# A change to a kernel

A Trainium2 kernel in raw Bass. Each change is traced through the code before it is run; then its result is given, and at the end why.

## The inputs

From the reference program:

~~~python
D_MODEL = 1024
BATCH = 1
SEQ = 1024
DEPTH = 1
DEC_BATCH = 1
DEC_SEQ = 1024
PAST_LEN = 128
HEAD_DIM = 64
HEADS_PER_GROUP = 4
ATTN_PATTERNS = ((128, 1), (512, 4), (2048, 16))
N_ATTN_HEADS = HEADS_PER_GROUP * len(ATTN_PATTERNS)
ATTN_WIDTH = N_ATTN_HEADS * HEAD_DIM
ATTN_OUT_WIDTH = HEADS_PER_GROUP * HEAD_DIM
ROPE_DIM = HEAD_DIM // 4
ROPE_THETA = 500000.0
POOL_WINDOWS = (2, 4, 8, 16)
POOL_WIDTH = D_MODEL // 2
POOL_GROUP = POOL_WIDTH // len(POOL_WINDOWS)
IN_WIDTH = POOL_WIDTH + 3 * ATTN_WIDTH
D_FF = -(-8 * D_MODEL // (3 * 256)) * 256
BLOCK_Q = 64
NORM_EPS = 1e-6
kernel_name = "gated_pool_dilated_attn_encoder"
_drawn_inputs = setup_inputs
def setup_inputs(seed: int = 0) -> dict:
    key = jax.random.key(seed)
    ks = jax.random.split(key, 18)
    f32 = jnp.float32
    def dense(k, shape, fan_in):
        return jax.random.normal(k, shape, f32) * (fan_in ** -0.5)
    def gain(k, shape):
        return 1.0 + 0.05 * jax.random.normal(k, shape, f32)
    return {
        "x_prompt": jax.random.normal(ks[0], (BATCH, SEQ, D_MODEL), f32),
        "x_sample": jax.random.normal(ks[1], (DEC_BATCH, DEC_SEQ, D_MODEL), f32),
        "norm_mix": gain(ks[2], (DEPTH, D_MODEL)),
        "w_in": dense(ks[3], (DEPTH, D_MODEL, IN_WIDTH), D_MODEL),
        "pool_maps": dense(ks[4], (DEPTH, len(POOL_WINDOWS), POOL_GROUP, POOL_GROUP), POOL_GROUP),
        "pool_scale": gain(ks[5], (DEPTH, POOL_WIDTH)),
        "w_up_pool": dense(ks[6], (DEPTH, POOL_WIDTH, D_MODEL), POOL_WIDTH),
        "w_up_attn": dense(ks[7], (DEPTH, ATTN_OUT_WIDTH, D_MODEL), ATTN_OUT_WIDTH),
        "w_gate": dense(ks[8], (DEPTH, D_MODEL, 2 * D_MODEL), D_MODEL),
        "b_gate": 0.02 * jax.random.normal(ks[9], (DEPTH, 2 * D_MODEL), f32),
        "w_out": dense(ks[10], (DEPTH, D_MODEL, D_MODEL), D_MODEL),
        "norm_ffn": gain(ks[11], (DEPTH, D_MODEL)),
        "w_ffn_gate": dense(ks[12], (DEPTH, D_MODEL, D_FF), D_MODEL),
        "w_ffn_up": dense(ks[13], (DEPTH, D_MODEL, D_FF), D_MODEL),
        "w_ffn_down": dense(ks[14], (DEPTH, D_FF, D_MODEL), D_FF),
        "norm_final": gain(ks[15], (D_MODEL,)),
    }
def setup_inputs(seed=0):
    import zlib
    import numpy as np
    out = dict(_drawn_inputs(seed))
    spreads = {}
    factors = {'b_gate': 8.0}
    for name, (base, spread) in spreads.items():
        noise = np.random.default_rng([zlib.crc32(name.encode()), seed]).standard_normal(out[name].shape)
        drawn = base * np.exp(spread * noise) if base else spread * noise
        out[name] = __import__('jax').numpy.asarray(drawn.astype(out[name].dtype))
    for name, factor in factors.items():
        out[name] = (out[name] * factor).astype(out[name].dtype)
    return out
~~~

## The kernel

This version passes the check below. Parts that the changes do not touch are left out, as marked.

~~~python
from contextlib import ExitStack
import numpy as np
import concourse.bass as bass
from concourse import mybir
F32 = mybir.dt.float32
F32R = mybir.dt.float32r
ALU = mybir.AluOpType
ACT = mybir.ActivationFunctionType
AX_X = mybir.AxisListType.X
P = 128
SEQS, T, D = 2, 1024, 1024
KD = D // P
TT = T // P
H2 = 512
HEAD, HPG, GROUPS = 64, 4, 3
DIL = (1, 4, 8)
RADIUS = 64
AW = HEAD * HPG * GROUPS
PW = 512
POOL_GROUPS = 4
FF = 2816
FF_TILES = FF // P
EPS = 1e-6
ROPE_HALF, THETA = 8, 500000.0
REC = 2 * HEAD + 4
UNITS = 2 * TT
BIG = 3.0e38
CREDIT = {"bank_full": 3, "w_ready": 1, "p_ready": 1, "y_sum": 1, "y_ready": 2, "x_added": 8,
          "fin_ready": 8, "out_stored0": 16, "out_stored1": 16}
N_V = (11, 8, 8)
PER_SEQ = {
    "ss_ready": 24, "std_ready": 24, "xn_ready": 16, "hhi_ready": 32, "h_ready": 32,
# ... lines 33 to 35 left out
    "a_read": 16, "b_read": 16, "sig_ready": 76, "y_sum": 60, "yhi_ready": 60, "y_ready": 60,
    "x_added": 240, "fin_ready": 8, "bias_ready": 8,
}
DMA_SEMS = {"tab_in": 3, "gmix_in": 1, "gffn_in": 1, "gfin_in": 1}
DMA_SEMS.update({f"x_in{t}": 2 for t in range(TT)})
DMA_SEMS.update({"rec_in0": 4, "rec_in1": 4})
DMA_SEMS.update({f"o_stored{n}": 12 for n in range(4)})
DMA_SEMS.update({"out_stored0": 4, "out_stored1": 4})
PER_SEQ.update(DMA_SEMS)
def due(name, s, n):
    step = 16 if name in DMA_SEMS else 1
    return s * (PER_SEQ[name] * step) + (CREDIT.get(name, 0) + n * step)
def v_tokens(g):
    if g:
        return [P * j for j in range(TT)]
    return [64 + P * j for j in range(7)] + [0, 128, 768, 896]
def window(g, b):
    if g == 0:
        if b == 0:
            return 0, 256, (7, 8), 1
        if b == TT - 1:
            return T - 256, 256, (9, 10), 2
        return P * b - 64, 256, (b - 1, b), 0
    if g == 1:
        r = b // 2
        return 256 * r, 256, (2 * r, 2 * r + 1), 1 + b % 2
    return P * b, P, (b,), 3
def phase_steps(g):
    if g == GROUPS - 1:
        return [(("u", j), k) for j in reversed(range(8)) for k in range(KD)]
    tiles = [(("proj", g + 1, j), k) for j in range(8) for k in range(KD)]
    values = [(("proj", g + 1, 8 + v), k) for v in range(N_V[g + 1]) for k in range(KD)]
    steps, tiles = tiles[:2 * KD], tiles[2 * KD:]
    for n in range(len(tiles) // 4):
        steps += tiles[4 * n:4 * n + 4] + values[3 * n:3 * n + 3]
    return steps + values[len(tiles) // 4 * 3:]
def cut(g):
    steps = phase_steps(g)
    n_parts = 3 * UNITS if g < GROUPS - 1 else 3 * (UNITS - 2)
    cost = [1 if job[0] == "proj" and job[2] >= 8 else 2 for job, _ in steps]
    total, parts, at_time = sum(cost), [[] for _ in range(3 * UNITS)], 0
    for step, c in zip(steps, cost):
        parts[at_time * n_parts // total].append(step)
        at_time += c
    return parts
PARTS = [p for g in range(GROUPS) for p in cut(g)] + [[], [], []]
def done(first, last):
    return [job for p in PARTS[max(first, 0):last + 1] for job, k in p if k == KD - 1]
LAST = (GROUPS - 1) * UNITS
POOL_DVE = {LAST + 4: [("add", 3, 0, 1)], LAST + 5: [("add", 3, 2, 3)], LAST + 6: [("mean", 3)],
# ... lines 86 to 88 left out
POOL_ACT = {LAST + 7: 3, LAST + 11: 2, LAST + 14: 1}
MIX_ORDER = (1, 3, 2, 0)
# ... lines 91 to 93 left out
class Plan:
    def __init__(self):
        self.fills = [0] * 8
        self.job, self.before = {}, {}
# ... lines 98 to 120 left out
        self.gate0, self.gate_before = list(self.fills), list(self.reader)
# ... lines 122 to 124 left out
        self.ffn0, self.ffn_before = list(self.fills), list(self.reader)
        self.total = [n + FFN_STEPS * FFN_FILLS for n in self.fills]
    def norm(self, which):
        for t in range(TT):
            for half in range(2):
                self.take((f"n{which}", t, half), 2 * (t % 4) + half, "h_ready",
                          16 * (which - 1) + 2 * t + half + 1)
    def mix(self, j):
        self.take(("mix", j), 2 + j % 2, "mix_read", 2 * (3 - j // 2) + j % 2 + 1)
    def proj(self, g, j):
        bank = j % 2 if j < 8 or g and j >= 14 else 2 + j % 2
        if j < 8:
            self.take(("proj", g, j), bank, "rope_read", 8 * g + j + 1)
        else:
            self.take(("proj", g, j), bank, "v_ready", sum(N_V[:g]) + j - 8 + 1)
    def take(self, name, bank, sem, count):
        self.fills[bank] += 1
        self.job[name] = (bank, self.fills[bank])
        self.before[name] = self.reader[bank]
        self.reader[bank] = (sem, count)
GATE_STEPS, GATE_FILLS = 4, 4
GATE_FIRST, GATE_NEXT = ("a", "b", "up", "up", "a", "b"), ("up", "a", "b", "up", "a", "b")
GATE_BANK = {"up": 0, "a": 4, "b": 6}
FFN_STEPS, FFN_FILLS = FF_TILES // 2, 3
PLAN = Plan()
CHUNKS = []
# ... lines 151 to 156 left out
F_PROJ, F_GATE, F_FFN = sum(c[0] == 0 for c in CHUNKS), 3, 2
D_PROJ = sum(c[0] == 2 for c in CHUNKS)
F_TOTAL = F_PROJ + F_GATE * GATE_STEPS + F_FFN * FFN_STEPS
D_TOTAL = D_PROJ + GATE_STEPS + FFN_STEPS
RAW_PROJ = len(CHUNKS) // 2
DVE_STEPS = 129
RAW_TOTAL = RAW_PROJ + 5 * GATE_STEPS + 3 * FFN_STEPS
def order(g, j):
    if g == 0 and j < 4:
        return j % 2, j // 2
    return j // 2, j % 2
class Chain:
    def __init__(self, eng, sem):
        self.eng, self.sem, self.base, self.n = eng, sem, 0, 0
    def link(self, ins):
        self.n += 1
        ins.then_inc(self.sem, 1)
        self.eng.wait_ge(self.sem, self.base + self.n)
    def enter(self, i, per):
        saved = (self.base, self.n)
        self.base, self.n = self.base + self.n + i * per, 0
        return saved
    def leave(self, saved, steps, per):
        assert self.n == per, ("steps in the loop", self.n, per)
        self.base, self.n = saved[0], saved[1] + steps * per
def encoder(nc, x, w_in, maps, w_up_pool, w_up_attn, w_gate, w_out, w_fg, w_fu, w_fd,
# ... lines 183 to 185 left out
    with ctx:
        def sem(name):
            return ctx.enter_context(nc.semaphore(name))
        base = 16512
        def at(name, offset, shape, dt=F32):
            return nc.alloc_sbuf_tensor_at(name, [P] + shape, dt, offset=base + offset)
        h_hi, h_lo = at("h_hi", 0, [KD, T], F32R), at("h_lo", 32768, [KD, T], F32R)
        SLOT = 65536
# ... lines 194 to 196 left out
        XR = SLOT + 40960
        X = at("X", XR, [TT, D])
        qk = [at("qk_even", XR, [4, T]), at("qk_odd", XR + 16384, [4, T])]
        U = at("U", XR + 16384, [POOL_GROUPS, T + 16])
        YR = XR + 32768
# ... lines 202 to 206 left out
        MR = YR + 16384
        V = [at("V_even", MR, [11, 256]), at("V_odd", MR + 11264, [8, 256])]
# ... lines 209 to 216 left out
        mix_hi, mix_lo = at("mix_hi", MR, [4, T], F32R), at("mix_lo", MR + 16384, [4, T], F32R)
        m_hi, m_lo = at("m_hi", MR + 32768, [2, T], F32R), at("m_lo", MR + 40960, [2, T], F32R)
        squares, xn = at("squares", MR, [D]), at("xn", MR + 4096, [2, D])
        gain = at("gain", MR + 12288, [D])
        fin, g_fin = at("fin", MR + 16384, [2, D]), at("g_fin", MR + 24576, [D])
        SR = MR + 49152
        act_t = at("act_t", SR, [3, H2])
        off = [SR + 6144]
        def small(name, shape):
            n = int(np.prod(shape)) * 4
            o = off[0]
            off[0] = o + (n + 31) // 32 * 32
            return at(name, o, shape)
# ... lines 230 to 232 left out
        ss, std, rstd, mx = small("ss", [2]), small("std", [2]), small("rstd", [2]), small("mx", [2])
# ... lines 234 to 236 left out
        ps = ctx.enter_context(nc.psum_tensor("ps", [P, 8, H2], F32))
# ... lines 238 to 242 left out
        sems = {name: sem(name) for name in PER_SEQ}
        (ss_ready, std_ready, xn_ready, hhi_ready, h_ready, rope_read, qk_ready, v_ready, s_read,
         negmax_ready, p_ready, pt_ready, o_ready, u_ready, pooled_ready, pool_hi_ready, pool_ready, mix_read,
         mix_hi_ready, mixed_ready, diff_ready, weight_ready, merged, mhi_ready, mT_ready, a_read, b_read, sig_ready, y_sum, yhi_ready,
         y_ready, x_added, fin_ready, bias_ready, tab_in, gmix_in, gffn_in, gfin_in) = (
            sems[name] for name in PER_SEQ if not name[-1].isdigit())
        x_in = [sems[f"x_in{t}"] for t in range(TT)]
        rec_in = [sems[f"rec_in{t}"] for t in range(2)]
        o_stored = [sems[f"o_stored{t}"] for t in range(4)]
        out_stored = [sems[f"out_stored{t}"] for t in range(2)]
        def filled(s, b, n):
            return s * PLAN.total[b] + (CREDIT["bank_full"] + n)
        def split_by(s, slot, n):
            return s * (F_TOTAL if slot < 2 else D_TOTAL) + (CREDIT["w_ready"] + n)
        x_t = x.rearrange("s (t p) d -> s t p d", p=P)
        out_t = out.rearrange("s (t p) d -> s t p d", p=P)
        block = ctx.enter_context(nc.Block())
        @block.sync
        def _(sp):
            def cols(w):
                return w.rearrange("(k p) c -> p k c", p=P)
# ... lines 264 to 268 left out
            def r3(r, n):
                return raw[r][:, 0:n * P].rearrange("p (k c) -> p k c", c=P)
            def raws_free(s, i, r):
                cols_split = sp.snap(s * F_TOTAL + (i * F_GATE + (F_PROJ + 1)))
                rows_split = sp.snap(s * D_TOTAL + (i + (D_PROJ + 1)))
                sp.wait_ge(w_ready[r], cols_split)
                sp.wait_ge(w_ready[2 + r], rows_split)
            def load_x(s, tiles):
                for t in tiles:
                    sp.wait_ge(fin_ready, due("fin_ready", s, t + 1 - TT))
                    sp.dma_start(X[:, t, :], x_t[s, t]).then_inc(x_in[t], 16)
            def gate_chunks(s, i, kinds):
                for n, kind in enumerate(kinds):
                    j, r = n // 3, n % 2
                    if n < 2:
                        raws_free(s, i, r)
                    else:
                        sp.wait_ge(w_ready[r], split_by(s, r, i * F_GATE + (F_PROJ + n // 2)))
                    if kind == "up":
                        col = bass.ds(i * 256 + P * j, P)
                        sp.dma_start(r3(r, 4), upp_c[:, :, col]).then_inc(raw_in[r], 16)
                        sp.dma_start(raw[r][:, 4 * P:6 * P].rearrange("p (k c) -> p k c", c=P),
                                     upa_c[:, :, col]).then_inc(raw_in[r], 16)
                    else:
                        col = bass.ds(i * 256 + (P * j + (D if kind == "b" else 0)), P)
                        sp.dma_start(r3(r, 8), w_gate_c[:, :, col]).then_inc(raw_in[r], 16)
                    if n == 1 and kinds is GATE_FIRST:
                        for q in range(4):
                            stored = sp.snap(due(f"o_stored{q}", s, 12))
                            sp.wait_ge(o_stored[q], stored)
                        for t in range(TT):
                            sp.dma_start(rec[t // 4][:, t % 4, :, :],
                                         scratch[:, t * P:(t + 1) * P, :].rearrange("q t c -> t q c")
                                         ).then_inc(rec_in[t // 4], 16)
                for j in range(2):
                    sp.wait_ge(w_ready[j], split_by(s, j, i * F_GATE + (F_PROJ + 3)))
                    sp.dma_start(raw[j][:, :], w_out_r[i * 2 + j]).then_inc(raw_in[j], 16)
            with sp.Fori(0, SEQS) as s:
                done = [0] * 4
                load_x(s, [0])
                sp.dma_start(gain[:, :], norm_mix.partition_broadcast(P)).then_inc(gmix_in, 16)
                load_x(s, range(1, 4))
                for c, (slot, what, _) in enumerate(CHUNKS):
                    r, kind = c % 2, what[0]
                    if c == 2:
                        load_x(s, range(4, TT))
                        for dst, src in ((rope_sb[:, :, :], rope), (masks_sb[:, :, :], masks), (diag_sb[:, :], diag)):
                            sp.dma_start(dst, src).then_inc(tab_in, 16)
                    if c < 2:
                        sp.wait_ge(w_ready[2 + c], split_by(s, 2 + c, 0))
                    else:
                        before = CHUNKS[c - 2][0]
                        sp.wait_ge(w_ready[before], split_by(s, before, done[before]))
                    done[slot] += 1
                    if kind == "u":
# ... lines 324 to 330 left out
                    else:
                        at_c = PW + (AW if kind == "k" else 0) + 256 * what[1] + P * what[2]
                        src, dst = w_in_c[:, :, at_c:at_c + P], r3(r, 8)
                    sp.dma_start(dst, src).then_inc(raw_in[r], 16)
                gate_chunks(s, 0, GATE_FIRST)
                with sp.Fori(1, GATE_STEPS) as i:
                    gate_chunks(s, i, GATE_NEXT)
                f0 = F_PROJ + GATE_STEPS * F_GATE
                with sp.Fori(0, FFN_STEPS) as i:
                    for j in range(2):
                        col = bass.ds(i * 256 + P * j, P)
                        for k, w in enumerate((fg_c, fu_c)):
                            if j == 0:
                                sp.wait_ge(w_ready[2 + k], s * D_TOTAL + i + (1 + D_PROJ + GATE_STEPS))
                            else:
                                sp.wait_ge(w_ready[k], split_by(s, k, f0 + i * F_FFN + 1))
                            sp.dma_start(r3(k, 8), w[:, :, col]).then_inc(raw_in[k], 16)
                    for j in range(2):
                        sp.wait_ge(w_ready[j], split_by(s, j, f0 + i * F_FFN + 2))
                        sp.dma_start(raw[j][:, :], w_fd_r[i * 2 + j]).then_inc(raw_in[j], 16)
        @block.gpsimd
        def _(pool):
# ... lines 353 to 357 left out
            def split(s, r, n_raw, slot, width=D):
                pool.wait_ge(raw_in[r], (s * RAW_TOTAL + n_raw) * 16)
                chain.link(nc.gpsimd.tensor_tensor(w_hi[slot][:, 0:width], raw[r][:, 0:width],
                                                   zero[:, :].broadcast_to([P, width]), ALU.add))
                nc.gpsimd.tensor_tensor(w_lo[slot][:, 0:width], raw[r][:, 0:width],
                                        w_hi[slot][:, 0:width].bitcast(F32), ALU.subtract
                                        ).then_inc(w_ready[slot], 1)
            def gate_splits(s, i, kinds):
                def gate_use(b, n):
                    pool.wait_ge(bank_full[b], filled(s, b, i * GATE_FILLS + (PLAN.gate0[b] + n)))
                def used(job):
                    b, n = PLAN.job[job]
                    pool.wait_ge(bank_full[b], filled(s, b, n))
# ... lines 371 to 392 left out
            SPLITS = len(CHUNKS) + 8 * GATE_STEPS + 6 * FFN_STEPS
# ... lines 394 to 412 left out
                    def ffn_use(b, n):
                        pool.wait_ge(bank_full[b], filled(s, b, PLAN.ffn0[b] + i * FFN_FILLS + n))
# ... lines 415 to 430 left out
        def _(pe):
# ... lines 432 to 434 left out
            def col_job(bank, slot, half, ks, first, last, rhs=(h_hi, h_lo), w0=0):
                o = ps[:, bank, :]
                for k in ks:
                    wh = w_hi[slot][:, (w0 + k) * P:(w0 + k + 1) * P]
                    wl = w_lo[slot][:, (w0 + k) * P:(w0 + k + 1) * P]
                    rh, rl = (r[:, k, half * H2:(half + 1) * H2] for r in rhs)
                    nc.tensor.matmul(o, wh, rh, start=(k == first), stop=False)
                    nc.tensor.matmul(o, wh, rl, start=False, stop=False)
                    ins = nc.tensor.matmul(o, wl, rh, start=False, stop=(k == last))
                if ks[-1] == last:
                    ins.then_inc(bank_full[bank], 1)
            def perm(hx, k, g, first):
                d, n = DIL[g], T // DIL[g]
                return hx[:, k, :].rearrange("p (i r) -> p r i", r=d)[:, first // n, first % n:first % n + P]
# ... lines 449 to 483 left out
            def projections(s, part):
                for job, k in PARTS[part]:
                    if job[0] == "mix":
                        mix_job(s, job[1])
                    else:
                        proj_steps(s, job, [k])
# ... lines 490 to 505 left out
            def norm_transposes(s, which, tiles):
                for t in tiles:
                    pe.wait_ge(xn_ready, due("xn_ready", s, 8 * (which - 1) + t + 1))
                    for half in range(2):
                        b = PLAN.job[f"n{which}", t, half][0]
                        reader, n = PLAN.before[f"n{which}", t, half]
                        pe.wait_ge(sems[reader], due(reader, s, n))
                        for k in range(4):
                            c = (4 * half + k) * P
                            ins = nc.tensor.transpose(ps[:, b, k * P:(k + 1) * P], xn[:, t % 2, c:c + P],
                                                      ident_sb[:, :])
                        ins.then_inc(bank_full[b], 1)
# ... lines 518 to 584 left out
            def merged_transposes(s):
                for batch in range(2):
                    pe.wait_ge(merged, due("merged", s, batch + 1))
                    for pair in range(2):
                        job = ("mt", 2 * batch + pair)
                        b = PLAN.job[job][0]
                        reader, n = PLAN.before[job]
                        pe.wait_ge(sems[reader], due(reader, s, n))
                        for t in range(4):
                            ins = nc.tensor.transpose(ps[:, b, t * P:(t + 1) * P],
                                                      rec[batch][:, t, pair, 0:2 * HEAD], ident_sb[:, :])
                        ins.then_inc(bank_full[b], 1)
            def gate_step(s, i, kinds):
# ... lines 598 to 601 left out
                    def bank_read(b, name, count):
                        if j == 1:
                            pe.wait_ge(sems[name], due(name, s, count))
                        elif first:
                            reader, before = PLAN.gate_before[b]
                            pe.wait_ge(sems[reader], due(reader, s, before))
                        else:
                            pe.wait_ge(x_added, due("x_added", s, i * 16 + (b + 1 - 8)))
# ... lines 610 to 633 left out
                row_step(s, i + (D_PROJ + 1), i * 4, i * 16, reader)
            def ffn_step(s, i, first):
                for j in range(2):
                    jobs = [(c, half) for c in range(2) for half in range(2)]
                    if first and j == 0:
                        jobs = [(0, 0), (1, 0), (0, 1), (1, 1)]
                    for n, (c, half) in enumerate(jobs):
# ... lines 641 to 643 left out
                        if first:
# ... lines 645 to 651 left out
                            else:
                                pe.wait_ge(sems[reader], due(reader, s, before))
                                pe.wait_ge(h_ready, due("h_ready", s, 32))
                        else:
                            pe.wait_ge(x_added, due("x_added", s, i * 16 + (16 * GATE_STEPS + b + 1 - 8)))
                        if first and j == 0 and half == 0:
                            col_job(b, c, half, range(4), 0, KD - 1)
# ... lines 659 to 693 left out
        @block.scalar
        def _(act):
            act.sem_inc(p_ready, CREDIT["p_ready"])
            for n in range(2):
                act.sem_inc(out_stored[n], CREDIT[f"out_stored{n}"])
            for dst, src in ((ident_sb[:, :], ident), (p_scale[:, :], pool_scale), (b_g[:, :], b_gate),
                             (edge_sb[:, :, :], edge)):
                act.dma_start(dst, src).then_inc(const_in, 16)
            act.wait_ge(eps_set, 1)
            act.wait_ge(const_in, 16 * 4)
            def stats(s, n, t):
                nc.scalar.activation(squares[:, :], X[:, t, :], ACT.Square, accum_out=ss[:, t % 2:t % 2 + 1]
                                     ).then_inc(ss_ready, 1)
                act.wait_ge(ss_ready, due("ss_ready", s, n))
                nc.scalar.activation(std[:, t % 2:t % 2 + 1], ss[:, t % 2:t % 2 + 1], ACT.Sqrt,
                                     bias=eps[:, :], scale=1.0 / D).then_inc(std_ready, 1)
            def round_h(s, which, t):
                for half in range(2):
                    b, n = PLAN.job[f"n{which}", t, half]
                    act.wait_ge(bank_full[b], filled(s, b, n))
                    nc.scalar.copy(h_hi[:, 4 * half:4 * half + 4, t * P:(t + 1) * P],
                                   ps[:, b, :].rearrange("p (k q) -> p k q", q=P)).then_inc(hhi_ready, 1)
            def evict_v(s, g, v):
                b, n = PLAN.job["proj", g, 8 + v]
                act.wait_ge(bank_full[b], filled(s, b, n))
                nc.scalar.copy(V[g % 2][:, v, :], ps[:, b, 0:256]).then_inc(v_ready, 1)
            def exp_unit(s, unit):
                u = unit
                wid = window(unit // UNITS, unit % TT)[1]
                act.wait_ge(negmax_ready, due("negmax_ready", s, unit + 1))
                for h in range(2):
                    ins = nc.scalar.activation(prob[:, u % 2, h, 0:wid], masked[:, h, 0:wid], ACT.Exp,
                                               bias=o_st[:, u % 4, 2 * HEAD + h:2 * HEAD + h + 1],
                                               scale=HEAD ** -0.5,
                                               accum_out=o_st[:, u % 4, 2 * HEAD + 2 + h:2 * HEAD + 3 + h])
                ins.then_inc(p_ready, 1)
            def evict_probs(s, unit):
                wid = window(unit // UNITS, unit % TT)[1]
                b, n = PLAN.job["pt", unit]
                act.wait_ge(bank_full[b], filled(s, b, n))
                nc.scalar.copy(probT[:, 0:2 * wid // P, :],
                               ps[:, b, 0:2 * wid].rearrange("p (n q) -> p n q", q=P)
                               ).then_inc(pt_ready, 1)
            def evict_unit(s, unit):
                g, u = unit // UNITS, unit % UNITS
                b, n = PLAN.job["o", unit]
                act.wait_ge(bank_full[b], filled(s, b, n))
                nc.scalar.copy(o_st[:, u % 4, 0:2 * HEAD], ps[:, b, 0:2 * HEAD]).then_inc(o_ready, 1)
                act.wait_ge(o_ready, due("o_ready", s, unit + 1))
                pair, qb = u // TT, u % TT
                by_res = scratch[2 * g + pair].rearrange("(i r) c -> r i c", r=DIL[g])
                n = T // DIL[g] // P
                act.dma_start(by_res[qb // n, (qb % n) * P:(qb % n + 1) * P, :], o_st[:, u % 4, :]
                              ).then_inc(o_stored[u % 4], 16)
            def evict_mix(s, j):
                g, half = j // 2, j % 2
                b, n = PLAN.job["mix", j]
                act.wait_ge(bank_full[b], filled(s, b, n))
                nc.scalar.activation(U[:, g, 8 + half * H2:8 + (half + 1) * H2], ps[:, b, :], ACT.Identity,
                                     scale=p_scale[:, g:g + 1]).then_inc(mix_read, 1)
            def round_pooled(s, g):
                act.wait_ge(pooled_ready, due("pooled_ready", s, POOL_GROUPS - g))
                nc.scalar.copy(pool_hi[:, :], pooled[:, :]).then_inc(pool_hi_ready, 1)
            with act.Fori(0, SEQS) as s:
                for t in range(TT + 1):
                    if t < TT:
                        act.wait_ge(x_in[t], due(f"x_in{t}", s, 1))
                        stats(s, t + 1, t)
                    if t:
                        round_h(s, 1, t - 1)
                for n in range(2):
                    act.wait_ge(out_stored[n], due(f"out_stored{n}", s, 0))
                for v in range(N_V[0]):
                    evict_v(s, 0, v)
                for unit in range(GROUPS * UNITS + 1):
# ... lines 769 to 788 left out
                def round_mix(g):
                    act.wait_ge(mix_read, due("mix_read", s, 6 if g == MIX_ORDER[0] else 8))
                    nc.scalar.copy(mix_hi[:, g, :], U[:, g, 8:8 + T]).then_inc(mix_hi_ready, 1)
# ... lines 792 to 806 left out
                for t in range(TT):
                    act.dma_start(X[:, t, :], x_t[s, t]).then_inc(x_in[t], 16)
                with act.Fori(0, GATE_STEPS) as i:
                    for j in range(2):
                        f = i * 2 + j
                        nc.scalar.copy(b_now[:, :], b_g[:, :].rearrange("p (g f) -> p f g", g=2)[:, bass.ds(f, 1), :]
                                       .rearrange("p a g -> p (a g)")).then_inc(bias_ready, 1)
                        act.wait_ge(bias_ready, due("bias_ready", s, f + 1))
                        for half in range(2):
                            act.wait_ge(bank_full[4 + half], filled(s, 4 + half, i * GATE_FILLS + (PLAN.gate0[4 + half] + j + 1)))
                            act.wait_ge(y_ready, due("y_ready", s, f * 2 + (half - 1)))
                            nc.scalar.activation(act_t[:, half, :], ps[:, 4 + half, :], ACT.Sigmoid,
                                                 bias=b_now[:, 0:1]).then_inc(sig_ready, 1)
                        for half in range(2):
                            act.wait_ge(bank_full[6 + half], filled(s, 6 + half, i * GATE_FILLS + (PLAN.gate0[6 + half] + j + 1)))
                            act.wait_ge(y_sum, due("y_sum", s, f * 2 + half))
                            nc.scalar.activation(act_t[:, 2, :], ps[:, 6 + half, :], ACT.Sigmoid,
                                                 bias=b_now[:, 1:2]).then_inc(sig_ready, 1)
                            act.wait_ge(y_sum, due("y_sum", s, f * 2 + (half + 1)))
                            nc.scalar.copy(y_hi[j][:, half * H2:(half + 1) * H2], act_t[:, half, :]
                                           ).then_inc(yhi_ready, 1)
                act.dma_start(gain[:, :], norm_ffn.partition_broadcast(P)).then_inc(gffn_in, 16)
                for t in range(TT + 1):
                    if t < TT:
                        act.wait_ge(x_added, due("x_added", s, 16 * GATE_STEPS - 16 + 2 * (t + 1)))
                        if t == 0:
                            act.dma_start(g_fin[:, :], norm_final.partition_broadcast(P)
                                          ).then_inc(gfin_in, 16)
                        stats(s, TT + t + 1, t)
                    if t:
                        round_h(s, 2, t - 1)
                with act.Fori(0, FFN_STEPS) as i:
                    for j in range(2):
                        n = i * 4 + (16 + 2 * j)
                        for half in range(2):
                            act.wait_ge(bank_full[4 * j + half], filled(s, 4 * j + half, i * FFN_FILLS + (PLAN.ffn0[4 * j + half] + 1)))
                            act.wait_ge(y_ready, due("y_ready", s, n + (half - 1)))
                            nc.scalar.activation(act_t[:, half, :], ps[:, 4 * j + half, :], ACT.Silu
                                                 ).then_inc(sig_ready, 1)
# ... lines 846 to 849 left out
                for t in range(TT + 1):
                    if t < TT:
                        act.wait_ge(x_added, due("x_added", s, PER_SEQ["x_added"] - 16 + 2 * (t + 1)))
                        stats(s, 2 * TT + t + 1, t)
                    if t:
                        act.wait_ge(fin_ready, due("fin_ready", s, t))
                        act.dma_start(out_t[s, t - 1], fin[:, (t - 1) % 2, :]).then_inc(out_stored[(t - 1) % 2], 16)
            for n in range(2):
                act.wait_ge(out_stored[n], due(f"out_stored{n}", SEQS, 0))
        @block.vector
        def _(dve):
            dve.sem_inc(y_sum, CREDIT["y_sum"])
            dve.sem_inc(y_ready, CREDIT["y_ready"])
            dve.sem_inc(x_added, CREDIT["x_added"])
            dve.sem_inc(fin_ready, CREDIT["fin_ready"])
            nc.vector.memset(eps[:, :], EPS).then_inc(eps_set, 1)
            dve.wait_ge(const_in, 16 * 4)
            chain = Chain(dve, dve_chain)
            V_ = nc.vector
            def rsqrt(s, n, t):
                dve.wait_ge(std_ready, due("std_ready", s, n))
                chain.link(V_.reciprocal(rstd[:, t % 2:t % 2 + 1], std[:, t % 2:t % 2 + 1]))
            def norm(s, which):
                for t in range(TT + 1):
                    if t < TT:
                        rsqrt(s, 8 * (which - 1) + t + 1, t)
                        V_.scalar_tensor_tensor(out=xn[:, t % 2, :], in0=X[:, t, :], scalar=rstd[:, t % 2:t % 2 + 1],
                                                in1=gain[:, :], op0=ALU.mult, op1=ALU.mult).then_inc(xn_ready, 1)
                    if t:
                        v = t - 1
                        for half in range(2):
                            b = PLAN.job[f"n{which}", v, half][0]
                            dve.wait_ge(hhi_ready, due("hhi_ready", s, 16 * (which - 1) + 2 * v + half + 1))
                            at_h = (slice(None), slice(4 * half, 4 * half + 4), slice(v * P, (v + 1) * P))
                            V_.tensor_tensor(h_lo[at_h], ps[:, b, :].rearrange("p (k q) -> p k q", q=P),
                                             h_hi[at_h].bitcast(F32), ALU.subtract).then_inc(h_ready, 1)
            partner = [i + 8 if i < 8 else i - 8 if i < 16 else i for i in range(32)]
            def rope_job(s, g, j):
                tile, half = order(g, j)
                if j:
                    dve.wait_ge(qk_ready, due("qk_ready", s, 8 * g + j))
                b, n = PLAN.job["proj", g, j]
                dve.wait_ge(bank_full[b], filled(s, b, n))
                tok = slice(half * H2, (half + 1) * H2)
                V_.tensor_tensor(r_c[:, :], ps[:, b, :], rope_sb[:, 0, tok], ALU.mult)
                chain.link(V_.stream_shuffle(r_sh[:, :], ps[:, b, :], partner))
                V_.tensor_tensor(r_s[:, :], r_sh[:, :], rope_sb[:, 1, tok], ALU.mult).then_inc(rope_read, 1)
                dve.wait_ge(rope_read, due("rope_read", s, 8 * g + j + 1))
                d = DIL[g]
                n = H2 // d
                V_.tensor_tensor(qk[g % 2][:, tile, :].rearrange("p (r i) -> p r i", r=d)[:, :, half * n:(half + 1) * n],
                                 r_c[:, :].rearrange("p (i r) -> p r i", r=d),
                                 r_s[:, :].rearrange("p (i r) -> p r i", r=d), ALU.add
                                 ).then_inc(qk_ready, 1)
            def softmax_unit(s, unit):
# ... lines 905 to 918 left out
                V_.tensor_scalar(o_st[:, n % 4, 2 * HEAD:2 * HEAD + 2], mx[:, :], -HEAD ** -0.5, None, ALU.mult
                                 ).then_inc(negmax_ready, 1)
            def pool_stage(s, what, g, first=0, last=0):
                n_before = POOL_GROUPS - g
                w, a = 2 << g, 8 - (1 << g)
# ... lines 924 to 946 left out
                def heads(a):
                    return a.rearrange("p (t q h) -> p t q h", q=2, h=2)
# ... lines 949 to 970 left out
                total = r[:, :, 0:2, 0:2 * HEAD]
                chain.link(V_.tensor_tensor(total, total, r[:, :, 2:4, 0:2 * HEAD], ALU.add))
                V_.tensor_tensor(total, total, r[:, :, 4:6, 0:2 * HEAD], ALU.add).then_inc(merged, 1)
            def add_rows(s, i, fills0, fills_step, first):
                for idx in range(16):
                    b, t, n = idx % 8, idx // 2, idx % 2
                    dve.wait_ge(bank_full[b], filled(s, b, i * fills_step + (fills0[b] + first + idx // 8 + 1)))
                    xs = X[:, t, n * H2:(n + 1) * H2]
                    V_.tensor_tensor(xs, xs, ps[:, b, :], ALU.add).then_inc(x_added, 1)
            def y_low(s, j, half, n):
                dve.wait_ge(yhi_ready, due("yhi_ready", s, n))
                tok = slice(half * H2, (half + 1) * H2)
                V_.tensor_tensor(y_lo[j][:, tok], act_t[:, half, :], y_hi[j][:, tok].bitcast(F32), ALU.subtract
                                 ).then_inc(y_ready, 1)
            with dve.Fori(0, SEQS) as s:
                saved = chain.enter(s, DVE_STEPS)
                dve.wait_ge(gmix_in, due("gmix_in", s, 1))
                norm(s, 1)
                dve.wait_ge(tab_in, due("tab_in", s, 3))
                for j in range(8):
                    rope_job(s, 0, j)
                for unit in range(GROUPS * UNITS):
                    softmax_unit(s, unit)
# ... lines 994 to 1003 left out
                def merged_low(j):
                    dve.wait_ge(mhi_ready, due("mhi_ready", s, j + 1))
                    tok = slice((j // 2) * H2, (j // 2 + 1) * H2)
                    V_.tensor_tensor(m_lo[:, j % 2, tok], ps[:, j, :], m_hi[:, j % 2, tok].bitcast(F32),
                                     ALU.subtract).then_inc(mT_ready, 1)
# ... lines 1009 to 1012 left out
                with dve.Fori(0, GATE_STEPS) as i:
                    for j in range(2):
                        f = i * 2 + j
                        for half in range(2):
                            dve.wait_ge(sig_ready, due("sig_ready", s, f * 4 + (half + 1)))
                            dve.wait_ge(bank_full[half], filled(s, half, i * GATE_FILLS + (PLAN.gate0[half] + j + 1)))
                            a = act_t[:, half, :]
                            V_.tensor_tensor(a, a, ps[:, half, :], ALU.mult).then_inc(a_read, 1)
                        for half in range(2):
                            dve.wait_ge(sig_ready, due("sig_ready", s, f * 4 + (half + 3)))
                            b = 2 + half
                            dve.wait_ge(bank_full[b], filled(s, b, i * GATE_FILLS + (PLAN.gate0[b] + j + 1)))
                            c = act_t[:, 2, :]
                            V_.tensor_tensor(c, c, ps[:, 2 + half, :], ALU.mult).then_inc(b_read, 1)
                            dve.wait_ge(b_read, due("b_read", s, f * 2 + (half + 1)))
                            a = act_t[:, half, :]
                            V_.tensor_tensor(a, a, c, ALU.add).then_inc(y_sum, 1)
                            y_low(s, j, half, f * 2 + (half + 1))
                    for t in range(TT):
                        dve.wait_ge(x_in[t], due(f"x_in{t}", s, 2))
                    add_rows(s, i, PLAN.gate0, GATE_FILLS, 2)
                dve.wait_ge(gffn_in, due("gffn_in", s, 1))
                norm(s, 2)
                with dve.Fori(0, FFN_STEPS) as i:
                    for j in range(2):
                        for half in range(2):
                            b = 4 * j + 2 + half
                            dve.wait_ge(sig_ready, due("sig_ready", s, i * 4 + (32 + 2 * j + half + 1)))
                            dve.wait_ge(bank_full[b], filled(s, b, i * FFN_FILLS + (PLAN.ffn0[b] + 1)))
                            a = act_t[:, half, :]
                            V_.tensor_tensor(a, a, ps[:, b, :], ALU.mult).then_inc(y_sum, 1)
                        for half in range(2):
                            y_low(s, j, half, i * 4 + (16 + 2 * j + half + 1))
                    add_rows(s, i, PLAN.ffn0, FFN_FILLS, 1)
                dve.wait_ge(gfin_in, due("gfin_in", s, 1))
                for t in range(TT):
                    if t >= 2:
                        dve.wait_ge(out_stored[t % 2], due(f"out_stored{t % 2}", s, t // 2))
                    rsqrt(s, 16 + t + 1, t)
                    V_.scalar_tensor_tensor(out=fin[:, t % 2, :], in0=X[:, t, :], scalar=rstd[:, t % 2:t % 2 + 1],
                                            in1=g_fin[:, :], op0=ALU.mult, op1=ALU.mult
                                            ).then_inc(fin_ready, 1)
                chain.leave(saved, SEQS, DVE_STEPS)
def constants():
    inv = (THETA ** (-np.arange(ROPE_HALF, dtype=np.float32) / ROPE_HALF)).astype(np.float32)
    ang = np.arange(T, dtype=np.float32)[:, None] * inv[None, :]
    cos, sin = np.cos(ang.astype(np.float64)).T, np.sin(ang.astype(np.float64)).T
    rope = np.zeros((P, 2, T), np.float32)
    rope[:, 0] = 1.0
    for h in range(2):
        a, b = HEAD * h, HEAD * h + ROPE_HALF
        rope[a:b, 0], rope[b:b + ROPE_HALF, 0] = cos, cos
        rope[a:b, 1], rope[b:b + ROPE_HALF, 1] = -sin, sin
    q, k = np.arange(P)[:, None], np.arange(256)[None, :]
    masks = np.stack([np.where(np.abs(k - o - q) <= RADIUS, 0.0, -BIG) for o in (64, 0, 128)], 1)
    kk = np.arange(P)[None, :]
    diag = np.where(q % 2 == kk % 2, 0.0, -BIG)
    edge = np.ones((P, POOL_GROUPS, 16), np.float32)
    for g in range(POOL_GROUPS):
        w = 2 << g
        for c in range(16):
            i = c if c < 8 else T - 16 + c
            edge[:, g, c] = w / (min(i + w // 2, T) - max(i - w // 2, 0))
    return rope, masks.astype(np.float32), diag.astype(np.float32), np.eye(P, dtype=np.float32), edge
WEIGHTS = ("w_in", "pool_maps", "w_up_pool", "w_up_attn", "w_gate", "w_out", "w_ffn_gate", "w_ffn_up",
           "w_ffn_down", "norm_mix", "norm_ffn", "norm_final", "pool_scale", "b_gate")
COLUMNS = ("pool_scale", "b_gate")
def kernel(**inputs):
# ... lines 1081 to 1090 left out
    args = [nc.dram_tensor(n, a.shape, F32, kind="ExternalInput").ap() for n, a in arrays.items()]
    consts = [nc.inline_tensor(c, n).ap() for c, n in zip(constants(), ("rope", "masks", "diag", "ident", "edge"))]
    scratch = nc.dram_tensor("records", (2 * GROUPS, T, REC), F32, kind="Internal").ap()
    out = nc.dram_tensor("out", (SEQS, T, D), F32, kind="ExternalOutput").ap()
# ... lines 1095 to 1099 left out
~~~

## The check

Each version is built for the chip and then run in the instruction-level simulator with its race detector on. The run must end, and the outputs must be finite and agree with the reference within bounds. A version can fail by a data race, a semaphore race, a deadlock, NaN or inf, wrong values, a read of memory that it has not written, or a refusal by the build. The simulator fills memory that was never written with NaN and refuses most reads of bytes that still belong to an earlier tile.

## Change 1, to the kernel above

~~~diff
--- before.py
+++ after.py
@@ -26,7 +26,7 @@
 UNITS = 2 * TT
 BIG = 3.0e38
 CREDIT = {"bank_full": 3, "w_ready": 1, "p_ready": 1, "y_sum": 1, "y_ready": 2, "x_added": 8,
-          "fin_ready": 8, "out_stored0": 16, "out_stored1": 16}
+          "out_stored": 16}
 N_V = (11, 8, 8)
 PER_SEQ = {
     "ss_ready": 24, "std_ready": 24, "xn_ready": 16, "hhi_ready": 32, "h_ready": 32,
@@ -36,11 +36,10 @@
     "a_read": 16, "b_read": 16, "sig_ready": 76, "y_sum": 60, "yhi_ready": 60, "y_ready": 60,
     "x_added": 240, "fin_ready": 8, "bias_ready": 8,
 }
-DMA_SEMS = {"tab_in": 3, "gmix_in": 1, "gffn_in": 1, "gfin_in": 1}
+DMA_SEMS = {"tab_in": 3, "gmix_in": 1, "gffn_in": 1, "gfin_in": 1, "out_stored": 8}
 DMA_SEMS.update({f"x_in{t}": 2 for t in range(TT)})
 DMA_SEMS.update({"rec_in0": 4, "rec_in1": 4})
 DMA_SEMS.update({f"o_stored{n}": 12 for n in range(4)})
-DMA_SEMS.update({"out_stored0": 4, "out_stored1": 4})
 PER_SEQ.update(DMA_SEMS)
 def due(name, s, n):
     step = 16 if name in DMA_SEMS else 1
@@ -217,8 +216,8 @@
         mix_hi, mix_lo = at("mix_hi", MR, [4, T], F32R), at("mix_lo", MR + 16384, [4, T], F32R)
         m_hi, m_lo = at("m_hi", MR + 32768, [2, T], F32R), at("m_lo", MR + 40960, [2, T], F32R)
         squares, xn = at("squares", MR, [D]), at("xn", MR + 4096, [2, D])
-        gain = at("gain", MR + 12288, [D])
-        fin, g_fin = at("fin", MR + 16384, [2, D]), at("g_fin", MR + 24576, [D])
+        gain, g_fin = at("gain", MR + 12288, [D]), at("g_fin", MR + 4096, [D])
+        x_first = at("x_first", MR + 16384, [TT, D])
         SR = MR + 49152
         act_t = at("act_t", SR, [3, H2])
         off = [SR + 6144]
@@ -244,12 +243,11 @@
         (ss_ready, std_ready, xn_ready, hhi_ready, h_ready, rope_read, qk_ready, v_ready, s_read,
          negmax_ready, p_ready, pt_ready, o_ready, u_ready, pooled_ready, pool_hi_ready, pool_ready, mix_read,
          mix_hi_ready, mixed_ready, diff_ready, weight_ready, merged, mhi_ready, mT_ready, a_read, b_read, sig_ready, y_sum, yhi_ready,
-         y_ready, x_added, fin_ready, bias_ready, tab_in, gmix_in, gffn_in, gfin_in) = (
+         y_ready, x_added, fin_ready, bias_ready, tab_in, gmix_in, gffn_in, gfin_in, out_stored) = (
             sems[name] for name in PER_SEQ if not name[-1].isdigit())
         x_in = [sems[f"x_in{t}"] for t in range(TT)]
         rec_in = [sems[f"rec_in{t}"] for t in range(2)]
         o_stored = [sems[f"o_stored{t}"] for t in range(4)]
-        out_stored = [sems[f"out_stored{t}"] for t in range(2)]
         def filled(s, b, n):
             return s * PLAN.total[b] + (CREDIT["bank_full"] + n)
         def split_by(s, slot, n):
@@ -275,8 +273,7 @@
                 sp.wait_ge(w_ready[2 + r], rows_split)
             def load_x(s, tiles):
                 for t in tiles:
-                    sp.wait_ge(fin_ready, due("fin_ready", s, t + 1 - TT))
-                    sp.dma_start(X[:, t, :], x_t[s, t]).then_inc(x_in[t], 16)
+                    sp.dma_start(x_first[:, t, :], x_t[s, t]).then_inc(x_in[t], 16)
             def gate_chunks(s, i, kinds):
                 for n, kind in enumerate(kinds):
                     j, r = n // 3, n % 2
@@ -694,15 +691,14 @@
         @block.scalar
         def _(act):
             act.sem_inc(p_ready, CREDIT["p_ready"])
-            for n in range(2):
-                act.sem_inc(out_stored[n], CREDIT[f"out_stored{n}"])
+            act.sem_inc(out_stored, CREDIT["out_stored"])
             for dst, src in ((ident_sb[:, :], ident), (p_scale[:, :], pool_scale), (b_g[:, :], b_gate),
                              (edge_sb[:, :, :], edge)):
                 act.dma_start(dst, src).then_inc(const_in, 16)
             act.wait_ge(eps_set, 1)
             act.wait_ge(const_in, 16 * 4)
-            def stats(s, n, t):
-                nc.scalar.activation(squares[:, :], X[:, t, :], ACT.Square, accum_out=ss[:, t % 2:t % 2 + 1]
+            def stats(s, n, t, x_now=X):
+                nc.scalar.activation(squares[:, :], x_now[:, t, :], ACT.Square, accum_out=ss[:, t % 2:t % 2 + 1]
                                      ).then_inc(ss_ready, 1)
                 act.wait_ge(ss_ready, due("ss_ready", s, n))
                 nc.scalar.activation(std[:, t % 2:t % 2 + 1], ss[:, t % 2:t % 2 + 1], ACT.Sqrt,
@@ -758,11 +754,9 @@
                 for t in range(TT + 1):
                     if t < TT:
                         act.wait_ge(x_in[t], due(f"x_in{t}", s, 1))
-                        stats(s, t + 1, t)
+                        stats(s, t + 1, t, x_first)
                     if t:
                         round_h(s, 1, t - 1)
-                for n in range(2):
-                    act.wait_ge(out_stored[n], due(f"out_stored{n}", s, 0))
                 for v in range(N_V[0]):
                     evict_v(s, 0, v)
                 for unit in range(GROUPS * UNITS + 1):
@@ -829,12 +823,10 @@
                 for t in range(TT + 1):
                     if t < TT:
                         act.wait_ge(x_added, due("x_added", s, 16 * GATE_STEPS - 16 + 2 * (t + 1)))
-                        if t == 0:
-                            act.dma_start(g_fin[:, :], norm_final.partition_broadcast(P)
-                                          ).then_inc(gfin_in, 16)
                         stats(s, TT + t + 1, t)
                     if t:
                         round_h(s, 2, t - 1)
+                act.dma_start(g_fin[:, :], norm_final.partition_broadcast(P)).then_inc(gfin_in, 16)
                 with act.Fori(0, FFN_STEPS) as i:
                     for j in range(2):
                         n = i * 4 + (16 + 2 * j)
@@ -853,15 +845,13 @@
                         stats(s, 2 * TT + t + 1, t)
                     if t:
                         act.wait_ge(fin_ready, due("fin_ready", s, t))
-                        act.dma_start(out_t[s, t - 1], fin[:, (t - 1) % 2, :]).then_inc(out_stored[(t - 1) % 2], 16)
-            for n in range(2):
-                act.wait_ge(out_stored[n], due(f"out_stored{n}", SEQS, 0))
+                        act.dma_start(out_t[s, t - 1], X[:, t - 1, :]).then_inc(out_stored, 16)
+            act.wait_ge(out_stored, due("out_stored", SEQS, 0))
         @block.vector
         def _(dve):
             dve.sem_inc(y_sum, CREDIT["y_sum"])
             dve.sem_inc(y_ready, CREDIT["y_ready"])
             dve.sem_inc(x_added, CREDIT["x_added"])
-            dve.sem_inc(fin_ready, CREDIT["fin_ready"])
             nc.vector.memset(eps[:, :], EPS).then_inc(eps_set, 1)
             dve.wait_ge(const_in, 16 * 4)
             chain = Chain(dve, dve_chain)
@@ -870,10 +860,11 @@
                 dve.wait_ge(std_ready, due("std_ready", s, n))
                 chain.link(V_.reciprocal(rstd[:, t % 2:t % 2 + 1], std[:, t % 2:t % 2 + 1]))
             def norm(s, which):
+                x_now = x_first if which == 1 else X
                 for t in range(TT + 1):
                     if t < TT:
                         rsqrt(s, 8 * (which - 1) + t + 1, t)
-                        V_.scalar_tensor_tensor(out=xn[:, t % 2, :], in0=X[:, t, :], scalar=rstd[:, t % 2:t % 2 + 1],
+                        V_.scalar_tensor_tensor(out=xn[:, t % 2, :], in0=x_now[:, t, :], scalar=rstd[:, t % 2:t % 2 + 1],
                                                 in1=gain[:, :], op0=ALU.mult, op1=ALU.mult).then_inc(xn_ready, 1)
                     if t:
                         v = t - 1
@@ -971,8 +962,8 @@
                 total = r[:, :, 0:2, 0:2 * HEAD]
                 chain.link(V_.tensor_tensor(total, total, r[:, :, 2:4, 0:2 * HEAD], ALU.add))
                 V_.tensor_tensor(total, total, r[:, :, 4:6, 0:2 * HEAD], ALU.add).then_inc(merged, 1)
-            def add_rows(s, i, fills0, fills_step, first):
-                for idx in range(16):
+            def add_rows(s, i, fills0, fills_step, first, rnd):
+                for idx in range(8 * rnd, 8 * rnd + 8):
                     b, t, n = idx % 8, idx // 2, idx % 2
                     dve.wait_ge(bank_full[b], filled(s, b, i * fills_step + (fills0[b] + first + idx // 8 + 1)))
                     xs = X[:, t, n * H2:(n + 1) * H2]
@@ -987,6 +978,7 @@
                 dve.wait_ge(gmix_in, due("gmix_in", s, 1))
                 norm(s, 1)
                 dve.wait_ge(tab_in, due("tab_in", s, 3))
+                dve.wait_ge(out_stored, due("out_stored", s, 0))
                 for j in range(8):
                     rope_job(s, 0, j)
                 for unit in range(GROUPS * UNITS):
@@ -1030,10 +1022,11 @@
                             y_low(s, j, half, f * 2 + (half + 1))
                     for t in range(TT):
                         dve.wait_ge(x_in[t], due(f"x_in{t}", s, 2))
-                    add_rows(s, i, PLAN.gate0, GATE_FILLS, 2)
+                    for rnd in range(2):
+                        add_rows(s, i, PLAN.gate0, GATE_FILLS, 2, rnd)
                 dve.wait_ge(gffn_in, due("gffn_in", s, 1))
                 norm(s, 2)
-                with dve.Fori(0, FFN_STEPS) as i:
+                def ffn_y(i):
                     for j in range(2):
                         for half in range(2):
                             b = 4 * j + 2 + half
@@ -1043,15 +1036,19 @@
                             V_.tensor_tensor(a, a, ps[:, b, :], ALU.mult).then_inc(y_sum, 1)
                         for half in range(2):
                             y_low(s, j, half, i * 4 + (16 + 2 * j + half + 1))
-                    add_rows(s, i, PLAN.ffn0, FFN_FILLS, 1)
+                with dve.Fori(0, FFN_STEPS - 1) as i:
+                    ffn_y(i)
+                    for rnd in range(2):
+                        add_rows(s, i, PLAN.ffn0, FFN_FILLS, 1, rnd)
+                ffn_y(FFN_STEPS - 1)
                 dve.wait_ge(gfin_in, due("gfin_in", s, 1))
-                for t in range(TT):
-                    if t >= 2:
-                        dve.wait_ge(out_stored[t % 2], due(f"out_stored{t % 2}", s, t // 2))
-                    rsqrt(s, 16 + t + 1, t)
-                    V_.scalar_tensor_tensor(out=fin[:, t % 2, :], in0=X[:, t, :], scalar=rstd[:, t % 2:t % 2 + 1],
-                                            in1=g_fin[:, :], op0=ALU.mult, op1=ALU.mult
-                                            ).then_inc(fin_ready, 1)
+                for rnd in range(2):
+                    add_rows(s, FFN_STEPS - 1, PLAN.ffn0, FFN_FILLS, 1, rnd)
+                    for t in range(4 * rnd, 4 * rnd + 4):
+                        rsqrt(s, 16 + t + 1, t)
+                        V_.scalar_tensor_tensor(out=X[:, t, :], in0=X[:, t, :], scalar=rstd[:, t % 2:t % 2 + 1],
+                                                in1=g_fin[:, :], op0=ALU.mult, op1=ALU.mult
+                                                ).then_inc(fin_ready, 1)
                 chain.leave(saved, SEQS, DVE_STEPS)
 def constants():
     inv = (THETA ** (-np.arange(ROPE_HALF, dtype=np.float32) / ROPE_HALF)).astype(np.float32)
~~~

### Trace

1. The diff in order.
- `CREDIT` and `DMA_SEMS`: the credit on `fin_ready` goes. `out_stored0/1` become one `out_stored`, credit 16, eight stores a sequence.
- Layout: `fin` goes, `g_fin` moves from MR+24576 to MR+4096, and `x_first` appears at MR+16384, 8 x 4096 bytes.
- Semaphore unpacking: `out_stored` is added.
- `load_x`: the target becomes `x_first`, and the `fin_ready` wait goes.
- Scalar engine: `stats` takes a source, the `out_stored` waits before `evict_v` go, the `g_fin` load moves behind the second norm, and output stores read X.
- Vector engine: `norm(s, 1)` reads `x_first`, `out_stored` is awaited before the ropes, `add_rows` is cut into rounds, the last FFN step is peeled, and the final norm writes X in place.

2. Names and counts. The filter `not name[-1].isdigit()` yields `... gfin_in, out_stored`, because `out_stored` stands right after `gfin_in` in `DMA_SEMS`. The unpack matches. `due("out_stored", 1, 0)` is 128 + 16 = 144, which is the credit plus eight stores of 16. At the end `due(..., 2, 0)` is 272, again the full total. `fin_ready` without credit: the scalar engine waits 8s + t, and tile t-1's increment makes that value. These close.

3. Extent of `x_first`: MR+16384 + 32768 = MR+49152 = SR, so it ends where `act_t` begins. It lies over `mix_lo`, `m_hi`, `m_lo` and the last 3072 bytes of `V_odd` (MR+11264 to MR+19456). Can the s=1 loads meet the readers of these from s=0? SP gets there after its FFN loop, whose waits on `w_ready` come from splits far into the FFN. The gate readers are on PE, ahead of its FFN jobs. The first FFN step awaits `h_ready` 32, which follows the gate's adds. That ordering covers `mix_lo`, `m_hi` and `m_lo`.

4. Is `g_fin` over `xn[:, 0]` safe? Its DMA is issued after `round_h(s, 2, 7)`, which waited on `bank_full` from the last transposes of `xn`. The vector engine's writes to `xn` precede those transposes. The read waits on `gfin_in`. In s=1, `norm(s, 1)` writes `xn` from the same engine that read `g_fin`, with waits and a linked reciprocal between. This closes.

5. Final norm in place. For t=0, `add_rows(..., 0)` has added idx 0 to 7, tiles 0 to 3. `stats` waits `x_added` at 240 - 16 + 2 = 226 plus credit, and `rsqrt` waits `std_ready`, so Square has read X[0] before it is overwritten. For t=4 the scalar engine needs round 1's adds; those follow the final norm of tile 3, whose `stats` came at t=3. At t=4 it stores tile 3. At t=7 the pattern repeats. No cycle appears. The store follows `fin_ready`.

6. X reused by `qk` in s=1: the vector engine waits for 144 before its first `rope_job`, so every store has landed before `qk_even` is written. `DVE_STEPS` is unaffected, because `add_rows` adds no link and there are still eight `rsqrt` calls.

7. The wait removed from `load_x` protected more than X. In SP program order, at `c == 2`:
`load_x(s, range(4, TT))`
`for dst, src in ((rope_sb[:, :, :], rope), (masks_sb[:, :, :], masks), (diag_sb[:, :], diag)):`
Before, for s=1 and t=7, `load_x` waited `fin_ready` >= 8 + 8 + 0 = 16, that is all eight final norms of s=0. The table loads inherited that. Now what orders them?

8. SP's waits before the s=1 tables are its last FFN waits on `w_ready[0/1]`, then for c=0 and 1 `sp.wait_ge(w_ready[2 + c], split_by(s, 2 + c, 0))`, i.e. D_TOTAL + 1. That says Pool has split the last `w_ffn_down` chunks. The row matmuls of step 10 consume those splits afterwards, and no printed SP wait covers their completion, nor the last `x_added` or `yhi_ready`. The `w_ready` wait for c=2 itself comes after the tables. The body of Pool's FFN splits is left out, but a split of weights cannot wait for the matmuls that use it.

9. Where do the tables lie? Their placement is left out, so the arena is added up. `rope_sb` is 2 x 1024 x 4 = 8192 bytes.
- `h_hi` and `h_lo` take 0 to 65536.
- SLOT to XR is 40960: four slots of `w_hi` and `w_lo` (32768) plus two `raw` (8192), full.
- XR to YR is 32768: the two `qk` tiles fill it during the ropes.
- YR to MR is 16384, and `y_hi`, `y_lo` for two j of 4096 each need exactly 16384.
- MR to SR is 49152.
- SR is 16512 + 204800 = 221312; `act_t` ends at 227456, and 224 KiB is 229376, so 1920 bytes remain for the small tensors.
Thus `rope_sb` cannot be in the small area, nor in the full regions, which are in use during the ropes. Only YR to MR and MR to SR are left.

10. Case YR: `y_hi`/`y_lo` are the only FFN tensors whose sizes fill that region. PE's row jobs of FFN step 10 read them while the s=1 table DMAs write the bytes, unordered by step 8. The scalar engine's late `y_hi` write is exposed as well.
Case MR: below MR+16384 the tables would lie on `squares`, `xn` or `gain`, all live when they load in the first norm. MR+16384 upward is now `x_first` throughout, so the table DMAs would write over `x_first` loads and over tiles that `stats` and `norm(s, 1)` still read. The Trainium skill's DMA page says two DMAs are not ordered by queue or engine; only a completion semaphore orders them, and none is awaited between these.
Either placement leaves two unordered accesses to the same bytes.

11. Does the reload each sequence fit? Yes: tables with private bytes would need one load, like `ident_sb`; reloading points to reused bytes, the `y` area being the natural place. In s=0 that case has no earlier reader of `y`, so the fault first arises at the turn to s=1.

12. Other consequences of the lost wait. The s=1 `gain` load also lost `fin_ready`, but `gain` is last read in `norm(s, 2)`, before `h_ready` 32, which PE awaited in its first FFN step; it closes. On `x_in[t]`, the s=1 increment to 48 follows the vector engine's gate wait at 32 by the same path; it closes.

13. Weighing: counts, in-place final norm and `g_fin` hold. The table loads lose their only ordering against the end of the previous sequence, and the byte budget leaves no quiet place for `rope_sb`. Values might also be wrong, but the race detector meets the unordered pair first. The forecast is a data race on the table bytes; the residual doubt is the unprinted layout.

Verdict before the run: it fails with a data race (chance of passing: 10 in 100).

### Result

The version failed with a data race.

~~~text
RaceCondition: Single-core race (core 0)
WRITE(rope_sb_69) without proper synchronization with prior op READ(y_hi0_65) which is DVE instruction #748, but this WRITE is only synchronized with DVE instructions through #741. The current op is SDMA packets on HWDGE queue of SP (qSPDynamicHW) engines 0,1,2,3,4,5,6,7,8,9,10,11,12,13,14,15 (#161 on engine 0).
Prior Instruction I-9053 : DVE TensorTensor wait:S[yhi_ready]>=R[DVE_tmp_9050] out=[dt.float32r@y_lo0_67_set:[[1024, 128], [1, 512]]] in=[dt.float32@act_t_97_set:[[1536, 128], [1, 512]], dt.float32@y_hi0_65_set:[[1024, 128], [1, 512]]] op=AluOpType.subtract  update:S[y_ready]++1
Current Instruction I-173 :  SP DMACopy out=[dt.float32@rope_sb_69_set:[[2048, 128], [1, 2048]]] in=[dt.float32@rope_set:[[2048, 128], [1, 2048]]] queue=qSPDynamicHW mode=Copy oob_is_err=True cce_op=AluOpType.bypass single_packet=False ant_dge_precooked=True  update:S[tab_in]+=16
~~~

## Trying a fix

Step 10, case YR, with step 8's lost order, found it: DVE's `y_low` read of `y_hi0` (#748) meets SP's `rope_sb` load, synchronized only through #741. The tables need one wait for s=0's last `x_added`, whose 8 credits let s=0 pass.

~~~diff
--- before.py
+++ after.py
@@ -310,4 +310,5 @@
                     if c == 2:
                         load_x(s, range(4, TT))
+                        sp.wait_ge(x_added, due("x_added", s, 0))
                         for dst, src in ((rope_sb[:, :, :], rope), (masks_sb[:, :, :], masks), (diag_sb[:, :], diag)):
                             sp.dma_start(dst, src).then_inc(tab_in, 16)
~~~

For s=1 the wait asks for 248: 8 credits and all 240 adds. The last adds follow `y_low` on DVE and await `bank_full` of the final row matmuls, so every reader and writer of `y` is done; s=0 asks for the credit alone. Later increments come from DVE in order, and the adds need nothing that SP issues later, so no deadlock appears. Left-out aliases of `x_first` are the main remaining risk. Chance of passing: 85 in 100.

The patched version passed the check.

The run confirms that one wait suffices in this check; the patched version was not run on a chip. The patch cures the fault and keeps the whole change. That the last adds cover the row matmuls' reads of `y` rests partly on the left-out `row_step`. It gives up overlap: in s=1 the tables, and SP's loads behind them, wait for s=0's adds. Waiting for `out_stored` at `due("out_stored", s, 0)` would order more.

## Why change 1 failed

The deciding rule is that a DMA into reused bytes needs an order after the earlier reads and writes of them. The message reports it for a read; the Trainium skill's architecture page calls unsynchronised access to the same memory a real hazard. In the passing kernel the protection was `sp.wait_ge(fin_ready, due("fin_ready", s, t + 1 - TT))`, which the tables inherited in SP's program order. A chip could read table values as `y_hi`; not run.

The trace in hindsight. Steps 7 and 8 decided it, and both hold: by the message, the waits that remain reach DVE only through #741, short of the `y_low` read at #748.

Steps 9 to 11 rested on left-out placement: the slots and `raw`, the positions of `rope_sb` and of `y_hi` and `y_lo`, and private bytes for `ident_sb` were inferred. The message settles one point: `rope_sb` overlaps `y_hi`, so case YR holds.

Step 10 named PE's row jobs and the scalar write of `y_hi`; the message names the DVE read in `y_low`, which that step did not list. It does not report those other two pairs; the `x_added` wait of the patched version orders them too, for PE as far as the printed lines show. Step 3 leaves out `merged_low`, which runs on the vector engine, reads `m_hi` and writes `m_lo`; the vector engine reaches `h_ready` 32 only after it, so the order that step 3 names covers it too. Its list of what lies under `x_first` holds only tensors whose placement is printed.

To carry over. When a change drops a wait, list every later instruction of that engine that relied on it in program order, and whatever waits on those instructions; for each, check that the earlier accesses to its bytes are still ordered before it.
